# A change to a kernel

A Trainium2 kernel in Tile. Each change is traced through the code before it is run; then its result is given, and at the end why.

## The inputs

From the reference program:

~~~python
D_MODEL = 1024
BATCH = 1
SEQ = 256
DEPTH = 1
HEAD_DIM = 64
FOX_HEADS = 8
FOX_WIDTH = FOX_HEADS * HEAD_DIM
DIFF_HEADS = 4
DIFF_QK_WIDTH = DIFF_HEADS * 2 * HEAD_DIM
DIFF_V_DIM = 2 * HEAD_DIM
DIFF_V_WIDTH = DIFF_HEADS * DIFF_V_DIM
IN_WIDTH = 3 * FOX_WIDTH + FOX_HEADS + 2 * DIFF_QK_WIDTH + DIFF_V_WIDTH + 2 * D_MODEL
MEM_LEN = 256
CROSS_HEADS = 4
CROSS_WIDTH = CROSS_HEADS * HEAD_DIM
N_GROUPS = 4
EXPERTS_PER_GROUP = 8
N_EXPERTS = N_GROUPS * EXPERTS_PER_GROUP
TOP_K = 2
D_FF_EXPERT = 512
MOE_BLOCK = 256
Q_BLOCK = 128
ROPE_THETA = 10000.0
NORM_EPS = 1e-6
SUBLN_EPS = 1e-5
FGATE_BIAS_INIT = 3.0
DEPTH_2 = 2
CTX_LEN = 256
GRID_W = 64
N_MOD = 9
D_FF = 2816
EPS = 1e-6
A_HEADS = 4
A_HEAD_DIM = 128
A_WIDTH = A_HEADS * A_HEAD_DIM
MLSTM_CHUNK = 128
CONV_W = 3
B_GROUPS = 4
B_GROUP_DIM = 128
B_WIDTH = B_GROUPS * B_GROUP_DIM
SGU_CHUNK = 128
EVEN_IN = 4 * A_WIDTH + 4 * A_HEADS + 2 * B_WIDTH
EVEN_MIX = A_WIDTH + B_WIDTH
C_HEADS = 16
C_KV_HEADS = 4
def setup_inputs(seed=0):
    out = dict(first_inputs(seed))
    for name, value in second_inputs(seed + 1).items():
        if name != "x":
            out[name + "_2"] = value
    return out
def setup_inputs(seed=0):
    import zlib
    import numpy as np
    out = dict(_drawn_inputs(seed))
    spreads = {}
    factors = {'lambda_k1': 8.0,
     'lambda_q2': 8.0,
     'g_diff_sub': 3.488,
     'g_cross': 8.0,
     'g_mem': 8.0,
     'b_group': 32.344,
     'b_expert': 46.104,
     'g_final': 2.71,
     'mlstm_norm_2': 28.962,
     'sgu_norm_2': 23.516,
     'sgu_b_2': 11.827,
     'attn_sink_2': 200.0,
     'g_ffn': 8.0,
     'odd_w_out_2': 2.967}
    for name, (base, spread) in spreads.items():
        noise = np.random.default_rng([zlib.crc32(name.encode()), seed]).standard_normal(out[name].shape)
        drawn = base * np.exp(spread * noise) if base else spread * noise
        out[name] = __import__('jax').numpy.asarray(drawn.astype(out[name].dtype))
    for name, factor in factors.items():
        out[name] = (out[name] * factor).astype(out[name].dtype)
    return out
~~~

## The kernel

This version passes the check below. Parts that the changes do not touch are left out, as marked.

~~~python
import itertools
import math
from contextlib import ExitStack
import numpy as np
import concourse.bass as bass
import concourse.tile as tile
from concourse import mybir
from concourse._compat import with_exitstack
F32 = mybir.dt.float32
F32R = mybir.dt.float32r
BF16 = mybir.dt.bfloat16
I32 = mybir.dt.int32
AF = mybir.ActivationFunctionType
OP = mybir.AluOpType
AX = mybir.AxisListType
PSUM = bass.MemoryType.PSUM
D = 1024
KC = 8
T = 256
NEG = -1.0e30
BIG = 3.0e38
C_IDENT, C_UINC, C_ONES, C_LINC, C_USTR = 0, 128, 256, 384, 512
C_FOLD, C_IOTA, C_DIV4, C_MOD4 = 640, 672, 928, 960
C_PCOL, C_PM32, C_INVF, C_SGN, C_REV, C_SEL, C_N = 992, 993, 994, 995, 996, 1124, 1132
X_LOW, X_UP, X_ROPE, X_AX = 0, 1, 2, 3
ADA_TAGS = ("raw", "k4", "raw", "xh", "k4", "raw", "xl", "k4")
LOW = dict(f=(0, 1), b=(1, 1))
HALVES = (slice(0, 64), slice(64, 128))
ROUNDS = [list(range(4 * r, min(4 * r + 4, 22))) for r in range(6)]
class X2:
    def __init__(self, h, l):
        self.h, self.l = h, l
class Eng:
    def __init__(self, K, real, key):
        self.K, self.real, self.key = K, real, key
    def __getattr__(self, name):
        f = getattr(self.real, name)
        def call(*args, **kw):
            K = self.K
            if K.stream is not None:
                K.tc.cur_priority = K.stream.priority()
            r = f(*args, **kw)
            K.link(self.key, r)
            return r
        return call
class Engines:
    def __init__(self, K, nc):
        for key in ("tensor", "vector", "scalar", "gpsimd", "sync"):
            setattr(self, key, Eng(K, getattr(nc, key), key))
class Stream:
    def __init__(self, K, es, name, bufs, ps_bufs, unit):
        self.K, self.name, self.bufs = K, name, bufs
        self.pool = es.enter_context(K.tc.tile_pool(name=name, bufs=1))
        self.pp = es.enter_context(K.tc.tile_pool(name=name + "p", bufs=ps_bufs, space=PSUM))
        self.n = self.ada = self.lows = 0
        self.sq = None
        self.pool_low = LOW.get(name)
        self.unit = unit
        self.chain, self.side = {}, {}
        self.seg(0, 1)
    def seg(self, start, slope):
        self.start, self.slope, self.done = start, slope, 0.0
    def priority(self):
        return self.K.p0 + 10000000 + int(1000 * (self.start + self.slope * self.done))
    def low(self, nc):
        self.lows += 1
        return nc.gpsimd if self.pool_low and self.lows % self.pool_low[1] < self.pool_low[0] else nc.vector
    def t(self, tag, shape, dt=F32):
        self.n += 1
        return self.pool.tile(shape, dt, tag=tag, bufs=self.bufs[tag], name=f"{self.name}{tag}{self.n}")
    def ps(self, shape, dt=F32):
        self.n += 1
        return self.pp.tile(shape, dt, tag="ps", name=f"{self.name}ps{self.n}")
class Kern:
    def __init__(self, tc, I, dbg=None):
        self.tc, self.real, self.I, self.dbg = tc, tc.nc, I, dbg
        self.nc = Engines(self, tc.nc)
        self.cur = self.stream = None
        self.p0 = tc.cur_priority
        self.after = {}
    def link(self, key, r):
        if self.cur is None:
            return
        for prev in (self.cur.get(key), self.after.pop(key, None)):
            if prev is None:
                continue
            self.tc.add_manual_dep(
                r.ins, prev, mybir.DependencyInfo(mybir.DependencyClass.NoSync, mybir.DependencyReason.DATA),
                reason="stream order")
        self.cur[key] = r.ins.name
    def mm(self, out, lhsT, rhs, start, stop, **kw):
        self.nc.tensor.matmul(out, lhsT, rhs, start=start, stop=stop, **kw)
        if self.stream is not None:
            n = 1
            for d in rhs.shape[1:]:
                n *= d
            passes = 4 if rhs.dtype == F32 else 1
            self.stream.done += n * passes / 2400 * (min(out.shape[0], 128) / 128 if out.shape[0] == 32 else 1)
    def mm3(self, out, ah, al, bh, bl, start, stop):
        self.mm(out, ah, bh, start, False)
        self.mm(out, ah, bl, False, False)
        self.mm(out, al, bh, False, stop)
    def load(self, S, src):
        raw = S.t("raw", [128, S.unit])
        self.nc.sync.dma_start(raw, src)
        return raw
    def pair(self, S, src):
        if S.unit == 2048:
            raw = self.load(S, src)
            return raw[:, :1024], raw[:, 1024:]
        return [self.load(S, src[:, i * 1024:(i + 1) * 1024]) for i in range(2)]
    def misc(self, S, tag, shape, src, dt=F32):
        t = S.t(tag, shape, dt)
        self.real.gpsimd.dma_start(t, src)
        return t
    def split(self, S, src, n):
        keep, self.cur = self.cur, (S.side if self.cur is not None else None)
        h = S.t("sph", [128, n], F32R)
        l = S.t("spl", [128, n], F32R)
        self.nc.scalar.activation(h, src, AF.Copy)
        S.low(self.nc).tensor_tensor(l, src, h.bitcast(F32), op=OP.subtract)
        self.cur = keep
        return h, l
    def split_to(self, h, l, src, scale=None):
        nc = self.nc
        if scale is None:
            nc.scalar.activation(h, src, AF.Copy)
            nc.vector.tensor_tensor(l, src, h.bitcast(F32), op=OP.subtract)
        else:
            nc.scalar.activation(h, src, AF.Copy, scale=scale)
            nc.vector.scalar_tensor_tensor(l, src, scale, h.bitcast(F32), op0=OP.mult, op1=OP.subtract)
    def proj_f(self, S, raw, nk, X, out, k0=0, start=True, stop=True):
        for a in range(0, nk, 4):
            m = min(4, nk - a)
            h, l = self.split(S, raw[:, a * 128:(a + m) * 128], m * 128)
            for i in range(m):
                k = a + i
                self.mm3(out, h[:, i * 128:(i + 1) * 128], l[:, i * 128:(i + 1) * 128],
                         X.h[k0 + k], X.l[k0 + k], start and k == 0, stop and k == nk - 1)
    def proj_t(self, S, srcs, X, n, out2):
        k = 0
        for raw in (r for src in srcs for r in self.pair(S, src)):
            for a in range(0, 1024, 512):
                h, l = self.split(S, raw[:, a:a + 512], 512)
                for i in range(512 // n):
                    hs, ls = h[:, i * n:(i + 1) * n], l[:, i * n:(i + 1) * n]
                    for b in range(2):
                        s = slice(b * 128, (b + 1) * 128)
                        self.mm3(out2[b], X.h[k][:, s], X.l[k][:, s], hs, ls, k == 0, k == KC - 1)
                    k += 1
    def newton(self, S, src, n, scale, eps):
        nc = self.nc
        v, y, t = S.t("c", [128, n]), S.t("c", [128, n]), S.t("c", [128, n])
        nc.vector.tensor_scalar(v, src, scale, eps, op0=OP.mult, op1=OP.add)
        nc.vector.tensor_scalar(t.bitcast(I32), v.bitcast(I32), 1, None, op0=OP.arith_shift_right)
        nc.vector.tensor_scalar(y.bitcast(I32), t.bitcast(I32), -1.0, float(0x5F3759DF), op0=OP.mult, op1=OP.add)
        u = None
        if n == 2:
            u = S.t("c", [128, n])
            nc.vector.tensor_scalar(u, src, -0.5 * scale, -0.5 * eps, op0=OP.mult, op1=OP.add)
        for _ in range(3):
            if n == 2:
                for i in range(2):
                    nc.vector.scalar_tensor_tensor(t[:, i:i + 1], y[:, i:i + 1], u[:, i:i + 1], y[:, i:i + 1],
                                                   op0=OP.mult, op1=OP.mult)
            else:
                nc.vector.scalar_tensor_tensor(t, y, -0.5, y, op0=OP.mult, op1=OP.mult)
                nc.vector.tensor_tensor(t, t, v, op=OP.mult)
            nc.vector.scalar_tensor_tensor(y, t, 1.5, y, op0=OP.add, op1=OP.mult)
        return y
    def bcast(self, S, cols, n, out):
        d = S.t("k2" if n > 2 else "k1", [128, n, 128])
        self.nc.vector.tensor_tensor(d, self.ident[:, None, :].to_broadcast([128, n, 128]),
                                     cols[:, :, None].to_broadcast([128, n, 128]), op=OP.mult)
        self.mm(out, self.ones, d.rearrange("p a b -> p (a b)"), True, True)
    def sumsq_f(self, S, chunks, out):
        last = len(chunks) - 1
        for c, ap in enumerate(chunks):
            sq = S.t("k1", [128, T])
            self.nc.scalar.activation(sq, ap, AF.Square)
            for b in range(2):
                self.mm(out[:, b:b + 1], sq[:, b * 128:(b + 1) * 128], self.ones[:, 0:1],
                        c == 0 and b == 0, c == last, skip_group_check=True)
    def squares(self, S, res, d):
        nc = self.nc
        for e in [d - 2] * (d > 0) + [d] * (d == 6):
            sq = S.t("k2", [128, 2, T])
            if e == 6:
                for i in range(2):
                    nc.scalar.activation(sq[:, i], res[:, e + i], AF.Square)
                S.sq = [S.sq[:, 0], sq[:, 0], sq[:, 1]]
                continue
            nc.scalar.activation(sq, res[:, e:e + 2], AF.Square)
            if e == 0:
                S.sq = sq
            elif e == 2:
                nc.gpsimd.tensor_tensor(S.sq, S.sq, sq, op=OP.add)
            else:
                nc.vector.tensor_tensor(S.sq, S.sq, sq, op=OP.add)
                nc.vector.tensor_tensor(S.sq[:, 0], S.sq[:, 0], S.sq[:, 1], op=OP.add)
    def rstd_bcast(self, S, chunks, eps):
        st = S.ps([128, 512])
        if S.sq is not None:
            for i, sq in enumerate(S.sq):
                for b in range(2):
                    self.mm(st[:, b:b + 1], sq[:, b * 128:(b + 1) * 128], self.ones[:, 0:1], i == 0 and b == 0, i == 2,
                            skip_group_check=True)
            S.sq = None
        else:
            self.sumsq_f(S, chunks, st)
        r = self.newton(S, st[:, 0:2], 2, 1.0 / (128 * len(chunks)), eps)
        bc = S.ps([128, 512])
        self.bcast(S, r, 2, bc[:, :T])
        return bc[:, :T]
    def head_rstd(self, S, y, eps):
        st = S.ps([128, 512])
        for c in range(4):
            sq = S.t("k1", [128, T])
            self.nc.scalar.activation(sq, y[:, c], AF.Square)
            for b in range(2):
                self.mm(st[:, 2 * c + b:2 * c + b + 1], sq[:, b * 128:(b + 1) * 128], self.ones[:, 0:1], True, True)
        return self.newton(S, st[:, 0:8], 8, 1.0 / 128, eps)
    def head_bcast(self, S, rstd):
        for u in range(2):
            bc = S.ps([128, 512])
            self.bcast(S, rstd[:, 4 * u:4 * u + 4], 4, bc)
            for i in range(2):
                yield bc[:, i * T:(i + 1) * T]
    def split_all(self, S, chunks, scale=None):
        xh = S.t("xh", [128, KC, T], F32R)
        xl = S.t("xl", [128, KC, T], F32R)
        for c in range(KC):
            self.split_to(xh[:, c], xl[:, c], chunks[c], scale)
        return X2([xh[:, c] for c in range(KC)], [xl[:, c] for c in range(KC)])
    def out_proj(self, S, src, X, res, gate):
        nc = self.nc
        for u in range(4):
            raw = self.pair(S, src[u])
            p = S.ps([128, 2, T])
            for i in range(2):
                self.proj_f(S, raw[i], KC, X, p[:, i])
            if gate is None:
                nc.vector.tensor_tensor(res[:, 2 * u:2 * u + 2], res[:, 2 * u:2 * u + 2], p, op=OP.add)
            else:
                self.update(res, p, gate, 2 * u)
            self.squares(S, res, 2 * u)
    def update(self, res, p, gate, d):
        for i in range(2):
            self.nc.vector.scalar_tensor_tensor(res[:, d + i], p[:, i], gate[:, d + i:d + i + 1], res[:, d + i],
                                                op0=OP.mult, op1=OP.add)
    def norm(self, S, res, g, shift=None, eps=1e-6, tag=None):
        nc = self.nc
        bc = self.rstd_bcast(S, res, eps)
        if tag is None:
            xh, xl = S.t("xh", [128, KC, T], F32R), S.t("xl", [128, KC, T], F32R)
            X = X2([xh[:, c] for c in range(KC)], [xl[:, c] for c in range(KC)])
        else:
            hh, ll = ([S.t(tag, [128, 4, T], F32R) for _ in range(2)] for _ in range(2))
            X = X2([hh[c // 4][:, c % 4] for c in range(KC)], [ll[c // 4][:, c % 4] for c in range(KC)])
# ... lines 260 to 273 left out
    def gated(self, S, src, n, out=None):
        nc = self.nc
        tag = "k1" if n <= 256 else "k2"
        t = S.t(tag, [128, n])
        nc.scalar.activation(t, src, AF.Tanh, scale=0.5)
        a = out if out is not None else S.t(tag, [128, n])
        nc.vector.scalar_tensor_tensor(a, t, 1.0, src, op0=OP.add, op1=OP.mult)
        return a
    def ffn(self, S, res, X, l, j, gate, other=()):
        nc = self.nc
        w_in, w_out = self.I["ffn_in"], self.I["ffn_out"]
        hh, hl = {}, {}
        tiles = {}
        def gate_up(f):
            raw = self.pair(S, w_in[l, j, f])
            if f == 0:
                p = [S.ps([128, 512])[:, :T] for _ in range(2)]
                for k0 in range(0, KC, 4):
                    w = [self.split(S, raw[s][:, k0 * 128:(k0 + 4) * 128], 512) for s in range(2)]
                    for k in range(4):
                        for s in range(2):
                            q = slice(k * 128, (k + 1) * 128)
                            self.mm3(p[s], w[s][0][:, q], w[s][1][:, q], X.h[k0 + k], X.l[k0 + k],
                                     k0 + k == 0, k0 + k == KC - 1)
            else:
                p = S.ps([128, 2, T])
                p = [p[:, 0], p[:, 1]]
                for s in range(2):
                    self.proj_f(S, raw[s], KC, X, p[s])
            a = self.gated(S, p[0], T)
            h = S.t("k1", [128, T])
            nc.vector.scalar_tensor_tensor(h, a, 0.5, p[1], op0=OP.mult, op1=OP.mult)
            if f % 2 == 0:
                tiles[f // 2] = S.t("k4", [128, 2, 2, T], F32R)
            th = tiles[f // 2]
            hh[f], hl[f] = th[:, f % 2, 0], th[:, f % 2, 1]
            self.split_to(hh[f], hl[f], h)
        def down(r):
            fs = ROUNDS[r]
            n = len(fs)
            p = None
            for u in range(n // 2):
                raw = self.pair(S, w_out[l, j, 2 * r + u])
                for a in range(4):
                    wh, wl = self.split(S, raw[a // 2][:, (a % 2) * 512:(a % 2) * 512 + 512], 512)
                    for dd in range(4 // n):
                        d = (u * 4 + a) * 4 // n + dd
                        if d % 2 == 0:
                            p = S.ps([128, 2, T])
                        for i, f in enumerate(fs):
                            q = slice((dd * n + i) * 128, (dd * n + i + 1) * 128)
                            self.mm3(p[:, d % 2], wh[:, q], wl[:, q], hh[f], hl[f], i == 0, i == n - 1)
                        if d % 2 == 1:
                            self.update(res, p, gate, d - 1)
                            if r == len(ROUNDS) - 1:
                                self.squares(S, res, d - 1)
        done = 0
        for r, fs in enumerate(ROUNDS):
            ahead = fs[-1] + 2 if r < len(ROUNDS) - 2 else 22
            while done < ahead:
                gate_up(done)
                done += 1
                for _ in itertools.islice(other, 2):
                    pass
            down(r)
    def mods_col(self, l, m, r):
        return self.mods[:, l, m, r, :]
    def ada(self, S, l, ms, tags):
        nc = self.nc
        for m in ms:
            p = S.ps([128, 512])
            for k in range(KC):
                tag = tags[S.ada % len(tags)]
                S.ada += 1
                raw = S.t(tag, [128, 1024])
# ... lines 349 to 359 left out
            if m in (1, 4, 7):
                nc.vector.tensor_scalar(out, out, 1.0, None, op0=OP.add)
            elif m in (2, 8):
                nc.vector.tensor_scalar(out, out, 0.5, None, op0=OP.mult)
            yield
    def logsig(self, S, z, shape):
        nc = self.nc
        def tile():
            t = S.t("c", [128, 16])
            if len(shape) == 2:
                return t.rearrange("p (a b) -> p a b", b=shape[1])
            return t.rearrange("p (a b c) -> p a b c", b=shape[1], c=shape[2])
        e, r, t2, q = (tile() for _ in range(4))
        nc.scalar.activation(e, z, AF.Abs)
        nc.scalar.activation(e, e, AF.Exp, scale=-1.0)
# ... lines 375 to 381 left out
        nc.vector.scalar_tensor_tensor(q, q, 1.0, e, op0=OP.add, op1=OP.mult)
        nc.vector.tensor_scalar(r, z, 0.0, None, op0=OP.min)
        nc.vector.scalar_tensor_tensor(r, q, -2.0, r, op0=OP.mult, op1=OP.add)
        return r
    def gates(self, S, src, n, X, bias, out):
        w = self.misc(S, "wg", [128, KC * n], src)
        h, l = S.t("wg", [128, KC * n], F32R), S.t("wg", [128, KC * n], F32R)
        self.split_to(h, l, w)
        p = S.ps([128, 512])
        for b in range(2):
            t = slice(b * 128, (b + 1) * 128)
            for k in range(KC):
                q = slice(k * n, (k + 1) * n)
                self.mm3(p[:, b * n:(b + 1) * n], X.h[k][:, t], X.l[k][:, t], h[:, q], l[:, q], k == 0, k == KC - 1)
        self.nc.vector.tensor_tensor(out, p[:, 0:2 * n].rearrange("p (b n) -> p b n", b=2),
                                     bias[:, None, :].to_broadcast([128, 2, n]), op=OP.add)
    def doubled(self, S):
        t = S.t("c72", [128, 2, 72])
        self.nc.vector.memset(t, 0.0)
        return t, t[:, :, 0:8], t[:, :, 64:72]
    def rows_hl(self, p, R):
        self.nc.scalar.activation(R, p, AF.Copy)
        self.nc.vector.tensor_tensor(R[64:72], p[64:72], R[64:72].bitcast(F32), op=OP.subtract)
    def softmax(self, S, ps, nks):
        nc = self.nc
        n = len(ps)
        nm, sm = S.t("c", [128, n, 2]), S.t("c", [128, n, 2])
        P = [S.t("k2", [128, 2, T]) for _ in range(n)]
        for i, p in enumerate(ps):
            if nks[0] == nks[1]:
                nc.vector.tensor_reduce(nm[:, i], p, axis=AX.X, op=OP.max, negate=True)
            else:
                for b, nk in enumerate(nks):
                    nc.vector.tensor_reduce(nm[:, i, b:b + 1], p[:, b, :nk], axis=AX.X, op=OP.max, negate=True)
            for b, nk in enumerate(nks):
                nc.scalar.activation(P[i][:, b, :nk], p[:, b, :nk], AF.Exp, bias=nm[:, i, b:b + 1],
# ... lines 418 to 420 left out
    def scaled(self, P, r, nks):
        for b, nk in enumerate(nks):
            self.nc.vector.tensor_scalar(P[:, b, :nk], P[:, b, :nk], r[:, b:b + 1], None, op0=OP.mult)
    def rope_tables(self, S):
# ... lines 425 to 434 left out
        lim = 3.1415925
        nc.vector.tensor_scalar(a, a, lim, -lim, op0=OP.min, op1=OP.max)
        rt = S.t("rope", [128, 2, T])
        h = S.t("k1", [128, T])
        nc.scalar.activation(h, a, AF.Sin, scale=0.5)
# ... lines 440 to 444 left out
    def rope(self, S, p, out, cos, sin, perm, scale):
        nc = self.nc
        q = S.t("k1", [128, T])
        nc.scalar.activation(q, p, AF.Copy, scale=scale)
        p2 = S.ps([128, 512])
        self.mm(p2[:, :T], perm, q, True, True)
        t = S.t("k1", [128, T])
        nc.vector.tensor_tensor(t, p2[:, :T], sin, op=OP.mult)
        nc.vector.tensor_tensor(out, q, cos, op=OP.mult)
        nc.vector.tensor_tensor(out, out, t, op=OP.add)
    def first_block(self, S):
        nc, I = self.nc, self.I
        xres = self.xres
        ident = self.ident
        X = self.norm(S, [xres[:, c] for c in range(KC)], self.gains[:, 0])
        mx = self.norm(S, [self.mem[c // 4][:, c % 4] for c in range(KC)], self.gains[:, 2], tag="k4")
        rt = self.rope_tables(S)
        z = S.t("c", [128, 2, 8])
        self.gates(S, I["w_fl"], 8, X, self.small["b_fgate"], z)
        ls = self.logsig(S, z, (2, 8))
        def values(src):
            p2 = [S.ps([128, 512]) for _ in range(2)]
            self.proj_t(S, [src[u] for u in range(2)], X, 512, p2)
            v = S.t("k4", [128, 2, 512])
            for b in range(2):
                nc.scalar.activation(v[:, b], p2[b], AF.Copy)
            return v
# ... lines 472 to 482 left out
        CK = (128, 256)
        def causal(p, b):
            self.mm(p[:, b, b * 128:(b + 1) * 128], self.ident_b, self.low_b, False, b == 1, skip_group_check=True)
        perm = self.misc(S, "ld", [128, 128], I["mats"][:, X_ROPE])
        def queries(src, c, rope):
            raw = self.pair(S, src[c])
            p = S.ps([128, 2, T])
            out = []
# ... lines 491 to 501 left out
        kc, vc = self.kcx, self.vcx
        raw = self.pair(S, I["w_ck"])
        p = S.ps([128, 2, T])
        for n in range(2):
# ... lines 506 to 509 left out
        for b in range(2):
            nc.vector.tensor_copy(vc[:, b], p2[b][:, :T])
        yah, yal = S.t("k4", [128, 4, T], F32R), S.t("k4", [128, 4, T], F32R)
        for c in range(4):
            q, k = qk
# ... lines 515 to 531 left out
            PT = S.t("k4", [128, 2, 2, T])
# ... lines 533 to 544 left out
        vd = values(I["w_dv"])
        yd = S.t("k4", [128, 4, T])
        for c in range(4):
            q, k = qk
# ... lines 549 to 561 left out
            for b, nk in enumerate(CK):
                A = S.t("k1", [128, T])
# ... lines 564 to 568 left out
            AT = S.t("k2", [128, 2, T])
# ... lines 570 to 583 left out
        def branch_gates(n):
            p = S.ps([128, 2, T])
            ts = []
            raw = self.pair(S, I["w_g"][n])
            for s in range(2):
                self.proj_f(S, raw[s], KC, X, p[:, s])
            for s in range(2):
                t = S.t("k1", [128, T])
                nc.scalar.activation(t, p[:, s], AF.Tanh, scale=0.5)
                ts.append(t)
            return ts
        rstd = self.head_rstd(S, yd, 1e-5)
        ahead = branch_gates(0)
        ybh, ybl = S.t("k4", [128, 4, T], F32R), S.t("k4", [128, 4, T], F32R)
        for c, bc in enumerate(self.head_bcast(S, rstd)):
            nc.vector.scalar_tensor_tensor(yd[:, c], yd[:, c], self.gdiff, bc, op0=OP.mult, op1=OP.mult)
# ... lines 600 to 602 left out
        XA = X2([yah[:, i] for i in range(4)], [yal[:, i] for i in range(4)])
        XB = X2([ybh[:, i] for i in range(4)], [ybl[:, i] for i in range(4)])
        mg = [S.t("k4", [128, 4, T]) for _ in range(2)]
        for n in range(8):
            ts = ahead if n == 0 else branch_gates(n)
            if n % 2 == 0:
                rb = self.load(S, I["w_br"][n // 2])
# ... lines 610 to 616 left out
        M = self.split_all(S, [mg[n // 4][:, n % 4] for n in range(8)], 0.5)
        self.out_proj(S, I["w_out"], M, xres, None)
        if self.dbg:
            self.dbg("x1", xres)
        X = self.norm(S, [xres[:, c] for c in range(KC)], self.gains[:, 1])
        raw = self.pair(S, I["w_cq"])
        q = S.t("k2", [128, 2, T])
        p = S.ps([128, 2, T])
        for n in range(2):
            self.proj_f(S, raw[n], KC, X, p[:, n])
        nc.scalar.activation(q, p, AF.Copy, scale=0.125)
        yy = S.t("k4", [128, 2, 2, T], F32R)
        ps = {}
        def scores(c):
            pp = [S.ps([128, 2, T]) for _ in range(2)]
            for b in range(2):
                for s, rows in enumerate(HALVES):
                    self.mm(pp[s][:, b], q[rows, c, b * 128:(b + 1) * 128], kc[rows, c], True, True)
            return pp
# ... lines 636 to 641 left out
        for c in range(2):
            PT = S.t("k4", [128, 2, 2, T])
# ... lines 644 to 658 left out
        Y = X2([yy[:, 0, 0], yy[:, 1, 0]], [yy[:, 0, 1], yy[:, 1, 1]])
        raw = self.load(S, I["w_co"])
# ... lines 661 to 668 left out
    def moe(self, S):
        nc, I, tc = self.nc, self.I, self.tc
        xres = self.xres
        n32 = [S.t("k4", [128, 4, T]) for _ in range(2)]
        keep = [n32[c // 4][:, c % 4] for c in range(KC)]
        bc = self.rstd_bcast(S, [xres[:, c] for c in range(KC)], 1e-6)
# ... lines 675 to 684 left out
        for b in range(2):
            for a in range(2):
# ... lines 687 to 690 left out
                self.split_to(hm[b][0][:, a * 512:(a + 1) * 512], hm[b][1][:, a * 512:(a + 1) * 512], pt)
        scratch = S.t("k4", [128, 1024])
        used = [0]
        def ct(n):
            used[0] += n
            return scratch[:, used[0] - n:used[0]]
# ... lines 697 to 699 left out
        L = ct(72).rearrange("p (b n) -> p b n", b=2)
        tt(L, p[:, :72].rearrange("p (b n) -> p b n", b=2),
           self.small["b_route"][:, None, :].to_broadcast([128, 2, 36]), op=OP.add)
        def first_max(src, n, fill):
            m, i1 = S.t("c", [128, 2]), S.t("c", [128, 2])
            eq, oh = ct(2 * n).rearrange("p (b n) -> p b n", b=2), ct(2 * n).rearrange("p (b n) -> p b n", b=2)
            io = iota[:, None, :n].to_broadcast([128, 2, n])
            red(m, src, axis=AX.X, op=OP.max)
            tt(eq, src, m[:, :, None].to_broadcast([128, 2, n]), op=OP.is_equal)
            ts(eq, eq, -fill, fill, op0=OP.mult, op1=OP.add)
            tt(eq, eq, io, op=OP.add)
            red(i1, eq, axis=AX.X, op=OP.min)
            tt(oh, io, i1[:, :, None].to_broadcast([128, 2, n]), op=OP.is_equal)
            return m, oh
        G = L[:, :, 0:4]
# ... lines 715 to 740 left out
        A = ct(64).rearrange("p (b n) -> p b n", b=2)
# ... lines 742 to 770 left out
        def onehot(base, n, b, shift=None):
            d = S.t("c", [128, 2])
            if shift is None:
                ts(d, dest[:, :, b], -float(base), None, op0=OP.add)
            else:
                tt(d, dest[:, :, b], shift.to_broadcast([128, 2]), op=OP.subtract)
            o, f = S.t("k1", [128, n], F32R), S.t("k1", [128, n])
            ts(f, iota[:, :n], d[:, 0:1], None, op0=OP.is_equal)
            stt(o, iota[:, :n], d[:, 1:2], f, op0=OP.is_equal, op1=OP.add)
            return o
        def scatter(slot):
            s = S.t("k1", [128, T])
            s2 = S.t("k1", [128, T])
            stt(s, rows[:, 0, 0], slot, rows[:, 1, 0], op0=OP.is_equal, op1=OP.mult)
            stt(s2, rows[:, 0, 1], slot, rows[:, 1, 1], op0=OP.is_equal, op1=OP.mult)
            tt(s, s, s2, op=OP.add)
            return s
        def combine(Y, s):
            for d in range(0, KC, 2):
                p = S.ps([128, 2, T])
                for i in range(2):
                    self.mm(p[:, i], Y[:, (d + i) * 128:(d + i + 1) * 128], s, True, True)
                nc.vector.tensor_tensor(xres[:, d:d + 2], xres[:, d:d + 2], p, op=OP.add)
        wg, wu, wd = I["w_eg"], I["w_eu"], I["w_ed"]
        def gather(pair):
            P = [onehot(256 * pair, 256, b) for b in range(2)]
            xg = [S.t("k4", [128, 4, T]) for _ in range(2)]
            for k in range(0, KC, 2):
                p = S.ps([128, 2, T])
                for i in range(2):
                    q = slice((k + i) * 128, (k + i + 1) * 128)
                    for b in range(2):
                        self.mm(p[:, i], hm[b][0][:, q], P[b], b == 0, False)
                        self.mm(p[:, i], hm[b][1][:, q], P[b], False, b == 1)
                nc.scalar.activation(xg[k // 4][:, k % 4:k % 4 + 2], p, AF.Copy)
            return xg
# ... lines 807 to 819 left out
        def experts_out(grp, a):
# ... lines 821 to 832 left out
            Y = S.t("k4", [128, 1024])
# ... lines 834 to 852 left out
        for a, src in enumerate((dest, w)):
# ... lines 854 to 864 left out
        def spill(e, j):
            def units(wt, u):
                return wt[bass.ds(e, 1), u:u + 4, :, bass.ds(j, 1)].rearrange("a k p b n -> p (a k) (b n)")
            P = [onehot(None, 32, b, base) for b in range(2)]
# ... lines 869 to 908 left out
            Y = S.t("k4", [128, 1024])
# ... lines 910 to 931 left out
    def conv_silu(self, S, p, n, scale, out):
        nc = self.nc
        w = self.conv
        x = S.t("k1", [128, T])
        nc.scalar.activation(x, p, AF.Copy, scale=w[:, 1, n:n + 1])
        nc.vector.scalar_tensor_tensor(x[:, 1:], p[:, :T - 1], w[:, 0, n:n + 1], x[:, 1:], op0=OP.mult, op1=OP.add)
        nc.vector.scalar_tensor_tensor(x[:, :T - 1], p[:, 1:], w[:, 2, n:n + 1], x[:, :T - 1],
                                       op0=OP.mult, op1=OP.add)
        t = S.t("k1", [128, T])
        nc.scalar.activation(t, x, AF.Tanh, scale=0.5)
        nc.vector.tensor_scalar(x, x, 0.5 * scale, None, op0=OP.mult)
        nc.vector.scalar_tensor_tensor(out, t, 1.0, x, op0=OP.add, op1=OP.mult)
    def gelu(self, S, src, n, out):
        nc = self.nc
        tag = "k1" if n <= 256 else "k2"
        s, x = S.t(tag, [128, n]), S.t(tag, [128, n])
        nc.scalar.activation(s, src, AF.Square)
        nc.scalar.activation(x, src, AF.Copy, scale=0.5)
        nc.vector.tensor_scalar(s, s, 0.044715, 1.0, op0=OP.mult, op1=OP.add)
        nc.vector.tensor_tensor(s, s, src, op=OP.mult)
        nc.scalar.activation(s, s, AF.Tanh, scale=math.sqrt(2.0 / math.pi))
        nc.vector.scalar_tensor_tensor(out, s, 1.0, x, op0=OP.add, op1=OP.mult)
    def even(self, S, res, X, gate, r):
        nc, I = self.nc, self.I
# ... lines 956 to 979 left out
        B = S.t("gc", [128, 2, 2, 4])
# ... lines 981 to 992 left out
        R = self.ctx_r if r == 1 else S.t("rope", [128, T], F32R)[:72]
# ... lines 994 to 1005 left out
        M = [mix[i // 4][:, i % 4] for i in range(8)]
        def project(h):
            raw = self.pair(S, I["e_qk"][h])
            p = S.ps([128, 2, T])
            for s in range(2):
                self.proj_f(S, raw[s], KC, X, p[:, s])
            q, k = S.t("q1", [128, T]), S.t("q1", [128, T])
            self.conv_silu(S, p[:, 0], h, 1.0, q)
            self.conv_silu(S, p[:, 1], 4 + h, 128.0 ** -0.5, k)
            if r == 1:
                self.real.gpsimd.dma_start(self.d_k[:, h], k)
                return q, None, k
            return q, self.misc(S, "ld", [128, T], self.d_k[:, h]), k
# ... lines 1019 to 1100 left out
        def attend(h, ws):
            ph = S.ps([128, 512])
            for b in range(2):
# ... lines 1104 to 1106 left out
                AT = S.t("k2", [128, nb * 128])
# ... lines 1108 to 1116 left out
        def out_gates(u):
            raw = self.pair(S, I["e_o"][u])
            p = S.ps([128, 2, T])
            for i in range(2):
                self.proj_f(S, raw[i], KC, X, p[:, i])
            t = S.t("k2", [128, 2, T])
            nc.scalar.activation(t, p, AF.Tanh, scale=0.5)
            return t
# ... lines 1125 to 1137 left out
    def odd_kv(self, S, X, k, v, rope):
        nc, I = self.nc, self.I
        raw = self.pair(S, I["o_k"])
        p = S.ps([128, 2, T])
        for n in range(2):
# ... lines 1143 to 1152 left out
    def odd(self, S, S2, res, X, gate):
        nc, I = self.nc, self.I
# ... lines 1155 to 1163 left out
        def project(u):
            raw = self.pair(S, I["o_q"][u] if u >= 0 else I["o_k"])
            pq[u] = S.ps([128, 2, T])
            for i in range(2):
                self.proj_f(S, raw[i], KC, X, pq[u][:, i])
        def turn(u):
            p = pq.pop(u)
            for i in range(2):
                q = S.t("q1", [128, T]) if u >= 0 else k[:, i]
                self.rope(S, p[:, i], q, *rope, 0.125 if u >= 0 else 1.0)
                qs[2 * u + i] = q
        def values():
            p = [S.ps([128, 512]) for _ in range(2)]
            self.proj_t(S, [I["o_v"]], X, T, [q[:, :T] for q in p])
            for b in range(2):
                nc.scalar.activation(v[:, b], p[b][:, :T], AF.Copy)
        def scores(n):
            j, b = n // 2, n % 2
            c = j // 4
            P = S2.t("k4", [128, 2, 512])
# ... lines 1184 to 1190 left out
            for s, pq in enumerate(pqs):
                self.mm(pq[:, o:o + 128], self.ident_b, self.up_b if b else self.low_b, False, True)
                nc.vector.tensor_reduce(nm[:, s:s + 1], pq, axis=AX.X, op=OP.max, negate=True)
            nc.vector.scalar_tensor_tensor(nm, sink, -1.0, nm, op0=OP.mult, op1=OP.min)
            nc.vector.tensor_tensor(sk, sink, nm, op=OP.add)
            for s in range(2):
# ... lines 1197 to 1199 left out
        def shares(P, sm, sk):
            nc.vector.tensor_tensor(sm, sm, sk, op=OP.add)
            nc.vector.reciprocal(sm, sm)
            nc.scalar.activation(P[:, 0], P[:, 0], AF.Copy, scale=sm[:, 0:1])
            nc.vector.tensor_scalar(P[:, 1], P[:, 1], sm[:, 1:2], None, op0=OP.mult)
        def flip(P, PT, b):
            pts = [S2.ps([128, 4, 128]) for _ in range(2)]
            for s in range(2):
                for i in range(4):
                    nc.tensor.transpose(pts[s][:, i], P[:, s, i * 128:(i + 1) * 128], self.ident)
            nc.vector.tensor_copy(PT[0][:, :, b * 128:(b + 1) * 128], pts[0])
            nc.scalar.activation(PT[1][:, :, b * 128:(b + 1) * 128], pts[1], AF.Copy)
# ... lines 1212 to 1216 left out
        P = {0: scores(0), 1: scores(1)}
# ... lines 1218 to 1220 left out
        for n in range(16):
            j, b = n // 2, n % 2
            if b == 0:
                PT = [S.t("k4", [128, 4, T]) for _ in range(2)]
# ... lines 1225 to 1227 left out
            if n < 14:
                P[n + 2] = scores(n + 2)
            if n % 4 == 2 and n < 10:
                project(n // 4 + 2)
            if n % 4 == 3 and n < 11:
                turn(n // 4 + 2)
            if b == 0:
# ... lines 1235 to 1242 left out
        Y = self.split_all(S, [y[:, j] for j in range(KC)])
        self.out_proj(S, I["o_out"], Y, res, gate)
    def modulated(self, S, res, l, m, r):
        return self.norm(S, [res[:, c] for c in range(KC)], self.mods_col(l, m + 1, r), shift=self.mods_col(l, m, r))
    def setup(self, S, es):
        nc, tc, I = self.nc, self.tc, self.I
        cp = es.enter_context(tc.tile_pool(name="cst", bufs=1))
        sp = self.real.sync
        def const(name, shape, src, dt=F32):
            t = cp.tile(shape, dt, name=name)
            self.real.gpsimd.dma_start(t, src)
            return t
        def first(name, shape, src):
            t = cp.tile(shape, F32, name=name)
            sp.dma_start(t, src)
            return t
# ... lines 1259 to 1263 left out
        self.ones = self.cst[:, C_ONES:C_ONES + 128]
        self.mem = [S.t("k4", [128, 4, T]) for _ in range(2)]
        for i in range(2):
            sp.dma_start(self.mem[i], I["mem"][i])
        mb = cp.tile([128, 3, 128], BF16, name="maskb")
# ... lines 1269 to 1272 left out
        sl = cp.tile([128, 8], F32R, name="sel")
# ... lines 1274 to 1276 left out
        def small(name, n, parts=128):
            t = cp.tile([128, n], F32, name="s_" + name)
            src = I[name]
            self.real.gpsimd.dma_start(t[:parts], src if parts == src.shape[0] else src.to_broadcast([parts, n]))
            self.small[name] = t[:parts]
# ... lines 1282 to 1285 left out
        pr, sm = S.t("q1", [128, 2, 64]), cp.tile([128, 4], F32, name="lams")
# ... lines 1287 to 1296 left out
        self.kcx = cp.tile([128, 2, T], F32, name="kcx")
        self.vcx = cp.tile([128, 2, T], F32, name="vcx")
        self.ctx_lf = cp.tile([128, 2, 2, 4], F32, name="ctxlf")
        self.ctx_r = cp.tile([128, T], F32R, name="ctxr")[:72]
        self.ctx_m = cp.tile([128, 1], F32, name="ctxm")[:64]
        self.mods = cp.tile([128, 2, 9, 2, 8], F32, name="mods")
        ct = cp.tile([128, 8, 2], F32, name="ctan")
        nc.scalar.activation(ct, cc, AF.Tanh, scale=0.5)
        nc.vector.scalar_tensor_tensor(ct, ct, 1.0, cc, op0=OP.add, op1=OP.mult)
        self.sc = cp.tile([128, 8, 32], F32, name="scol")
# ... lines 1307 to 1316 left out
        self.d_k = self.dram.tile([128, 4, T], F32, name="dk")
        self.d_v = self.dram.tile([128, 2, 512], F32, name="dv")
        self.d_kc = self.dram.tile([128, 2, T], F32, name="dkc")
        self.d_vc = self.dram.tile([128, 2, T], F32, name="dvc")
SEG = dict(first=(-5000, 1), ada=(0, 0), c0a=(300, 1.25), c0b=(530, 1.3), c0c=(680, 1.3), ada1=(950, 3), c1a=(1050, 3.4),
           route=(-5000, 1), moe=(375, 2.6), tok=(1050, 1.38))
@with_exitstack
def kernel_body(ctx: ExitStack, tc: tile.TileContext, I, out, dbg=None, stop=None):
    K = Kern(tc, I, dbg)
    nc = K.nc
    fore = Stream(K, ctx, "f", dict(raw=3, sph=3, spl=3, xh=1, xl=1, k1=7, k2=4, k4=6, c=16, q1=4, dg=2,
                                    ld=1, dst=6, wg=3, gc=5, c72=1, rope=1), 5, 2048)
    back = Stream(K, ctx, "b", dict(raw=3, sph=3, spl=3, xh=1, xl=1, k1=5, k2=4, k4=3, c=16, q1=2, wg=3, gc=4, c72=1),
                  3, 1024)
    K.dram = ctx.enter_context(tc.tile_pool(name="dram", bufs=1, space=bass.MemoryType.DRAM))
    K.setup(fore, ctx)
    def context():
# ... lines 1334 to 1339 left out
        X = K.modulated(back, c, 0, 0, 1)
# ... lines 1341 to 1344 left out
        X = K.modulated(back, c, 0, 3, 1)
# ... lines 1346 to 1349 left out
        X = K.modulated(back, c, 0, 6, 1)
# ... lines 1351 to 1353 left out
    def context_last():
# ... lines 1355 to 1357 left out
        X = K.modulated(back, c, 1, 0, 1)
# ... lines 1359 to 1361 left out
        X = K.modulated(back, c, 1, 3, 1)
# ... lines 1363 to 1366 left out
    def tokens(l):
        x = K.xres
        X = K.modulated(fore, x, l, 0, 0)
# ... lines 1370 to 1372 left out
        X = K.modulated(fore, x, l, 3, 0)
# ... lines 1374 to 1379 left out
        X = K.modulated(fore, x, l, 6, 0)
# ... lines 1381 to 1406 left out
def _units(w):
    k, n = w.shape
    return w.reshape(k // 128, 128, n // 128, 128).transpose(2, 1, 0, 3).reshape(n // 128, 128, k)
def _rows(w, n):
    per = 2048 // n
    return w.reshape(-1, per, 128, n).transpose(0, 2, 1, 3).reshape(-1, 128, 2048)
def _pairs(a, b=None):
    if b is None:
        a, b = a[0::2], a[1::2]
    return np.concatenate([a, b], -1)
def _cols(v):
    v = v.reshape(v.shape[:-1] + (-1, 128))
    return np.moveaxis(v, -1, 0)
def _feature(x):
    return x.T.reshape(8, 128, 256).transpose(1, 0, 2)
def _consts():
    c = np.zeros((128, C_N), np.float32)
# ... lines 1424 to 1441 left out
def _mats():
    i, j = np.arange(128)[:, None], np.arange(128)[None, :]
    return np.stack([np.where(j <= i, 0.0, NEG), np.where(j >= i, 0.0, NEG), (i ^ 32) == j, (i ^ 1) == j],
                    1).astype(np.float32)
def _axial():
    inv = np.float32(10000.0) ** (-np.arange(16, dtype=np.float32) / np.float32(16))
    t = np.arange(256)
    ang = np.concatenate([(t // 64).astype(np.float32)[:, None] * inv, (t % 64).astype(np.float32)[:, None] * inv], 1)
    f = (np.arange(128) % 64) // 2
    a = np.zeros((128, 2, 256), np.float32)
    a[:, 0] = np.cos(ang.astype(np.float64))[:, f].T
    a[:, 1] = np.sin(ang.astype(np.float64))[:, f].T * np.where(np.arange(128) % 2 == 0, -1.0, 1.0)[:, None]
    return a
def _arrays(i):
    w_in, L = i["w_in"][0], {}
# ... lines 1457 to 1460 left out
    L["ctx"] = _feature(i["ctx_2"][0])
    L["positions"] = i["positions"].reshape(1, 256)
    L["gains"] = _cols(np.stack([i["g_mix"][0], i["g_cross"][0], i["g_mem"][0], i["g_ffn"][0], i["g_final"],
                                 i["final_norm_2"]]))
    L["b_fgate"] = i["b_fgate"].reshape(1, 8)
    L["b_route"] = np.concatenate([i["b_group"], i["b_expert"]], 1)
    L["lam"] = np.concatenate([i["lambda_q1"], i["lambda_k1"], i["lambda_q2"], i["lambda_k2"]], 1)
    L["g_diff"] = i["g_diff_sub"].reshape(128, 1)
    L["w_f"] = _pairs(_units(w_in[:, 0:512]), _units(w_in[:, 512:1024]))
    L["w_fv"] = _rows(w_in[:, 1024:1536], 512)
    L["w_fl"] = w_in[:, 1536:1544].reshape(8, 128, 8).transpose(1, 0, 2).reshape(128, 64)
    L["w_d"] = _pairs(_units(w_in[:, 1544:2056]), _units(w_in[:, 2056:2568]))
    L["w_dv"] = _rows(w_in[:, 2568:3080], 512)
    L["w_g"] = _pairs(_units(w_in[:, 3080:4104]), _units(w_in[:, 4104:5128]))
    L["w_br"] = _pairs(_pairs(_units(i["w_branch_a"][0]), _units(i["w_branch_b"][0])))
    L["w_out"] = _pairs(_units(i["w_out"][0]))
    L["w_cq"] = _pairs(_units(i["w_cq"][0]))[0]
    L["w_ck"], L["w_cv"] = _pairs(_units(i["w_ckv"][0][:, :256]))[0], _rows(i["w_ckv"][0][:, 256:], 256)[0]
    L["w_co"] = _units(i["w_co"][0]).transpose(1, 0, 2).reshape(128, 2048)
    L["w_route"] = np.concatenate([i["w_group"][0], i["w_expert"][0]], 1).reshape(8, 128, 36).transpose(1, 0, 2)
    for n, k in (("w_eg", "w_exp_gate"), ("w_eu", "w_exp_up")):
        L[n] = i[k][0].reshape(8, 4, 8, 128, 512).transpose(0, 2, 3, 1, 4)
    L["w_ed"] = i["w_exp_down"][0].reshape(8, 4, 4, 128, 2, 512).transpose(0, 2, 4, 3, 1, 5).reshape(8, 8, 128, 4, 512)
    L["c2"] = np.stack([i["c_2"][0], i["c_ctx_2"]], 1).reshape(8, 128, 2).transpose(1, 0, 2)
    L["ada_w"] = i["ada_w_2"].reshape(2, 4, 2, 128, 9, 1024).transpose(0, 4, 1, 3, 2, 5).reshape(2, 9, 4, 128, 2048)
    L["ada_b"] = _cols(i["ada_b_2"].reshape(2, 9, 1024))
    L["ffn_in"] = np.stack([np.stack([_pairs(_units(w[:, :2816]), _units(w[:, 2816:])) for w in a])
                            for a in i["ffn_w_in_2"]])
    fo = i["ffn_w_out_2"].reshape(2, 2, 22, 128, 8, 128)
    a = fo[:, :, :20].reshape(2, 2, 5, 4, 128, 2, 4, 128).transpose(0, 1, 2, 5, 4, 6, 3, 7).reshape(2, 2, 10, 128, 2048)
    b = fo[:, :, 20:].transpose(0, 1, 3, 4, 2, 5).reshape(2, 2, 1, 128, 2048)
    L["ffn_out"] = np.concatenate([a, b], 2)
    ew = i["even_w_in_2"][0]
    L["e_qk"] = _pairs(_units(ew[:, :512]), _units(ew[:, 512:1024]))
    L["e_v"] = _rows(ew[:, 1024:1536], 512)
    L["e_o"] = _pairs(_units(ew[:, 1536:2048]))
    L["e_g"] = ew[:, 2048:2064].reshape(8, 128, 16).transpose(1, 0, 2).reshape(128, 128)
    L["e_u"] = _pairs(_units(ew[:, 2064:2576]))
    L["e_sv"] = _rows(ew[:, 2576:3088], 512)
    eo = i["even_w_out_2"][0]
    L["e_out"] = _pairs(_units(np.concatenate([eo[512:], eo[:512]])))
    L["conv"] = _cols(i["mlstm_conv_2"][0])
    L["gate_b"] = i["mlstm_gate_b_2"][0].reshape(1, 16)
    L["mnorm"] = i["mlstm_norm_2"][0].T
    L["sgu_n"] = i["sgu_norm_2"][0].reshape(4, 128).T
    L["wsT"] = i["sgu_ws_2"][0].transpose(2, 0, 1)
    L["sgu_b"] = i["sgu_b_2"][0].reshape(1, 512)
    ow = i["odd_w_qkv_2"][0]
    order = np.array([4 * (2 * c + s) + k for c in range(2) for k in range(4) for s in range(2)])
    L["o_q"] = _pairs(_units(ow[:, :1024].reshape(1024, 16, 64)[:, order].reshape(1024, 1024)))
    L["o_k"] = _pairs(_units(ow[:, 1024:1280]))[0]
    L["o_v"] = _rows(ow[:, 1280:1536], 256)[0]
    L["o_out"] = _pairs(_units(i["odd_w_out_2"][0].reshape(16, 64, 1024)[order].reshape(1024, 1024)))
    L["sink"] = i["attn_sink_2"][:, order]
    return {k: np.ascontiguousarray(v) for k, v in L.items()}
def kernel(**inputs):
# ... lines 1517 to 1520 left out
    I = {k: nc.dram_tensor(f"in_{k}_dram", a.shape, mybir.dt.from_np(a.dtype), kind="ExternalInput").ap()
         for k, a in arrays.items()}
    out = nc.dram_tensor("out_0_dram", (128, KC, T), F32, kind="ExternalOutput").ap()
# ... lines 1524 to 1526 left out
    y = r.results[0]["out_0_dram"]
    return np.ascontiguousarray(y.transpose(1, 0, 2).reshape(1024, 256).T).reshape(1, 256, 1024)
~~~

## The check

Each version is built for the chip and then run in the instruction-level simulator with its race detector on. The run must end, and the outputs must be finite and agree with the reference within bounds. A version can fail by a data race, a semaphore race, a deadlock, NaN or inf, wrong values, a read of memory that it has not written, or a refusal by the build. The simulator fills memory that was never written with NaN and refuses most reads of bytes that still belong to an earlier tile. Tile gives a tile its slot at its first write; tiles of one tag take their slots in the order in which the code first writes them, while other ready work may be reordered; a deadlock over slots is found when the kernel is built.

## Change 1, to the kernel above

~~~diff
--- before.py
+++ after.py
@@ -26,7 +26,7 @@
 ADA_TAGS = ("raw", "k4", "raw", "xh", "k4", "raw", "xl", "k4")
 LOW = dict(f=(0, 1), b=(1, 1))
 HALVES = (slice(0, 64), slice(64, 128))
-ROUNDS = [list(range(4 * r, min(4 * r + 4, 22))) for r in range(6)]
+ROUNDS = [[0, 1]] + [list(range(f, f + 4)) for f in range(2, 22, 4)]
 class X2:
     def __init__(self, h, l):
         self.h, self.l = h, l
@@ -154,18 +154,9 @@
         nc.vector.tensor_scalar(v, src, scale, eps, op0=OP.mult, op1=OP.add)
         nc.vector.tensor_scalar(t.bitcast(I32), v.bitcast(I32), 1, None, op0=OP.arith_shift_right)
         nc.vector.tensor_scalar(y.bitcast(I32), t.bitcast(I32), -1.0, float(0x5F3759DF), op0=OP.mult, op1=OP.add)
-        u = None
-        if n == 2:
-            u = S.t("c", [128, n])
-            nc.vector.tensor_scalar(u, src, -0.5 * scale, -0.5 * eps, op0=OP.mult, op1=OP.add)
         for _ in range(3):
-            if n == 2:
-                for i in range(2):
-                    nc.vector.scalar_tensor_tensor(t[:, i:i + 1], y[:, i:i + 1], u[:, i:i + 1], y[:, i:i + 1],
-                                                   op0=OP.mult, op1=OP.mult)
-            else:
-                nc.vector.scalar_tensor_tensor(t, y, -0.5, y, op0=OP.mult, op1=OP.mult)
-                nc.vector.tensor_tensor(t, t, v, op=OP.mult)
+            nc.vector.scalar_tensor_tensor(t, y, -0.5, y, op0=OP.mult, op1=OP.mult)
+            nc.vector.tensor_tensor(t, t, v, op=OP.mult)
             nc.vector.scalar_tensor_tensor(y, t, 1.5, y, op0=OP.add, op1=OP.mult)
         return y
     def bcast(self, S, cols, n, out):
@@ -193,11 +184,10 @@
             nc.scalar.activation(sq, res[:, e:e + 2], AF.Square)
             if e == 0:
                 S.sq = sq
-            elif e == 2:
+            else:
                 nc.gpsimd.tensor_tensor(S.sq, S.sq, sq, op=OP.add)
-            else:
-                nc.vector.tensor_tensor(S.sq, S.sq, sq, op=OP.add)
-                nc.vector.tensor_tensor(S.sq[:, 0], S.sq[:, 0], S.sq[:, 1], op=OP.add)
+                if e == 4:
+                    nc.vector.tensor_tensor(S.sq[:, 0], S.sq[:, 0], S.sq[:, 1], op=OP.add)
     def rstd_bcast(self, S, chunks, eps):
         st = S.ps([128, 512])
         if S.sq is not None:
@@ -313,7 +303,7 @@
             n = len(fs)
             p = None
             for u in range(n // 2):
-                raw = self.pair(S, w_out[l, j, 2 * r + u])
+                raw = self.pair(S, w_out[l, j, max(2 * r - 1, 0) + u])
                 for a in range(4):
                     wh, wl = self.split(S, raw[a // 2][:, (a % 2) * 512:(a % 2) * 512 + 512], 512)
                     for dd in range(4 // n):
@@ -329,7 +319,7 @@
                                 self.squares(S, res, d - 1)
         done = 0
         for r, fs in enumerate(ROUNDS):
-            ahead = fs[-1] + 2 if r < len(ROUNDS) - 2 else 22
+            ahead = 22 if r >= len(ROUNDS) - (2 if S.bufs["k4"] > 3 else 1) else fs[-1] + 2
             while done < ahead:
                 gate_up(done)
                 done += 1
@@ -1487,9 +1477,9 @@
     L["ffn_in"] = np.stack([np.stack([_pairs(_units(w[:, :2816]), _units(w[:, 2816:])) for w in a])
                             for a in i["ffn_w_in_2"]])
     fo = i["ffn_w_out_2"].reshape(2, 2, 22, 128, 8, 128)
-    a = fo[:, :, :20].reshape(2, 2, 5, 4, 128, 2, 4, 128).transpose(0, 1, 2, 5, 4, 6, 3, 7).reshape(2, 2, 10, 128, 2048)
-    b = fo[:, :, 20:].transpose(0, 1, 3, 4, 2, 5).reshape(2, 2, 1, 128, 2048)
-    L["ffn_out"] = np.concatenate([a, b], 2)
+    a = fo[:, :, 2:].reshape(2, 2, 5, 4, 128, 2, 4, 128).transpose(0, 1, 2, 5, 4, 6, 3, 7).reshape(2, 2, 10, 128, 2048)
+    b = fo[:, :, :2].transpose(0, 1, 3, 4, 2, 5).reshape(2, 2, 1, 128, 2048)
+    L["ffn_out"] = np.concatenate([b, a], 2)
     ew = i["even_w_in_2"][0]
     L["e_qk"] = _pairs(_units(ew[:, :512]), _units(ew[:, 512:1024]))
     L["e_v"] = _rows(ew[:, 1024:1536], 512)
~~~

### Trace

1. Hunks in order.
 - `ROUNDS` becomes [0,1], then [2..5], [6..9], [10..13], [14..17], [18..21]. There are still six rounds, and the short one moves to the front.
 - `newton` loses tile `u` (tag `c`) and the n == 2 branch. All n now use two VectorE instructions on `t`, `y`, `v`.
 - `squares` moves the e == 4 add on `S.sq` from VectorE to GpSimd. The fold of half 1 into half 0 stays on VectorE.
 - `down` indexes `w_out` by `max(2 * r - 1, 0) + u`.
 - `ahead` depends on `S.bufs["k4"]` (f: 6, b: 3).
 - `_arrays` builds `ffn_out` with the short unit first.

2. Does the packed array match the new rounds? `fo` is (2,2,22,128,8,128).
 - `fo[:, :, 2:]` holds 20 f-chunks, so `reshape(2, 2, 5, 4, 128, 2, 4, 128)` fits: 5 groups, 4 f, p, 2 halves, 4 d, 128. The transpose gives (group, half, p, d, f, col), hence 10 units of [128, 2048].
 - `fo[:, :, :2]` becomes (p, d 8, f 2, col), one unit of 2048.
 - `np.concatenate([b, a], 2)` puts the short unit at 0 and group g, half h at 1 + 2g + h.

3. Indices in `down`.
 - r = 0: n = 2, u in {0}, unit max(-1,0)+0 = 0.
 - r = 1: n = 4, units 1 and 2, group 0, f = 2..5.
 - r = 3: units 5 and 6, group 2, f = 10..13.
 - r = 5: units 9 and 10, group 4, f = 18..21; the last unit is 10 of 11.

 No index leaves the array, and every group meets its own f.

4. Columns within a unit.
 - For n = 2, `d = (u * 4 + a) * 4 // n + dd` gives 2a + dd. The column of (d, i) is d*256 + i*128, which within the 512-wide slice a is (dd*2 + i)*128, exactly `q`.
 - For n = 4, d = 4u + a, dd is 0 only, and `q` is i*128.
 - In both cases d runs 0..7, `p` is allocated at even d and updated at odd d. The weights are right.

5. The last round now has n = 4. Does `squares` still see finished pairs? `if r == len(ROUNDS) - 1` fires after `update(res, p, gate, d - 1)` at d = 1, 3, 5, 7, so it is called with 0, 2, 4, 6. Each pair of `res` has taken its sixth and final contribution by then, since all earlier rounds were emitted before. The e list is empty, [0], [2], [4, 6], as before.

6. Is every hh/hl written before `down` reads it? Back stream, 3 slots, so `22` applies only from r >= 5.
 - r = 0: ahead 3, gate_up 0,1,2; down reads 0,1.
 - r = 1: ahead 7, gate_up 3..6; down reads 2..5.
 - r = 2: ahead 11. r = 3: ahead 15.
 - r = 4: ahead 19, gate_up 15..18; down reads 14..17.
 - r = 5: ahead 22, gate_up 19,20,21; down reads 18..21.

 Each f is covered, and `done` ends at 22. Fore is the same except r = 4, ahead 22, then nothing at r = 5.

7. Could the k4 slots deadlock in back? Tile index is f // 2.
 - Before down(0): tiles 0, 1.
 - Before down(1): tiles 1, 2, 3. Tile 3 is first written in gate_up(6), after down(0), tile 0's last reader, was emitted; three live.
 - Before down(2): 3, 4, 5. Tiles 1 and 2 ended in down(1).
 - Before down(3): 5, 6, 7. Before down(4): 7, 8, 9.
 - Before down(5): 9, 10.

 The peak is 3 of 3. Had back used the 22 at r = 4, tiles 7, 8, 9, 10 would be four; the condition `S.bufs["k4"] > 3` prevents that. The earlier schedule also peaked at three (0, 1, 2 before its down(0)).

8. Fore at r = 4 holds tiles 7, 8, 9, 10, one more than the earlier peak of three, out of 6 slots. Two remain for anything interleaved through `other`. `ada` takes `raw = S.t(tag, [128, 1024])` per k, a transient staging tile; its following lines and its callers are left out. Whether `tokens` holds further k4 tiles across `ffn` is also not printed. In the printed lines `xres` is a persistent residual, X sits in `xh`/`xl`, and the attention tiles end before `norm`. Nothing shown fills three other slots.

9. `other`, where a call passes one, still advances at most two steps per gate_up, 22 gate_ups in total, so the number of advances per call is unchanged. Only their position relative to `down` shifts.

10. `newton` for n = 2: v = src*scale + eps; t = (y * -0.5) * y; t = t * v; y = (t + 1.5) * y, which is y(1.5 - 0.5 v y²). The old `u` equalled -0.5 v, so the iteration is the same up to rounding. `v` is written by the first `tensor_scalar` before any use and is [128, n] like t and y. Three `c` tiles out of 16 stay live. `src` in PSUM is now read once. All new operands are SBUF fp32 with one start partition, so the Trainium skill's hazard of two VectorE inputs in different quadrants does not arise.

11. `squares` at e == 4: ScalarE writes `sq`, `nc.gpsimd.tensor_tensor(S.sq, S.sq, sq, op=OP.add)` runs, then VectorE folds. `S.sq` and `sq` are `k2` SBUF tiles of [128, 2, T], so the skill's ban on GpSimd touching PSUM is respected. The preceding GpSimd add (e == 2) wrote the same `S.sq`: in these two adds each Q7 core serves partitions 16k..16k+15, so a core reads only its own output, but the order between the two comes from Tile's wait on the tracked tile. The Pool-to-VectorE read-after-write lies on the same tracked tile, for which Tile emits the semaphore.

12. Could the chain order form a cycle? `link` ties each engine's instructions in emission order; in back, `split`'s low half runs on GpSimd under `S.side`, a separate chain also in emission order. The added Pool instruction depends only on earlier ScalarE and Pool work. The fold precedes e == 6, where `S.sq` becomes `[S.sq[:, 0], sq[:, 0], sq[:, 1]]`; `rstd_bcast` reads those three with i == 2 closing the group. At most three of four k2 slots are live here.

13. Weighing: index, layout, coverage, slots and arithmetic all close. The riskiest new access is the fourth live k4 tile in fore at r = 4, bounded by `k4=6`, with unseen holders in `tokens` the only residue. Back is kept at three by the `> 3` test. The forecast is that the version passes.

Verdict before the run: it passes the check (chance of passing: 91 in 100).

### Result

The version passed the check.

## Why change 1 passed

A near version deadlocked:

~~~text
DeadlockException: Deadlock detected!
Tile bk4596_3320 (needed by I-3321, InstActivation from kernel.py::42) is waiting for a slot of tag 'k4' of pool 'b' (bufs=3); all of that tag's slots are held by bk4485_2707, bk4538_3010, bk4567_3165.
Tile bps627_3482 (needed by I-3483, InstMatmult from kernel.py::42) is waiting for a slot of tag 'ps' of pool 'bp' (bufs=3); all of that tag's slots are held by bps599_3327, bps615_3408, bps620_3443.
Tile braw648_3624 (needed by I-3625, InstDMACopy from kernel.py::42) is waiting for a slot of tag 'raw' of pool 'b' (bufs=3); all of that tag's slots are held by braw624_3476, braw635_3548, braw636_3550.
[cut]
~~~

From that version to this one:

~~~diff
--- before.py
+++ after.py
@@ -320,5 +320,5 @@
         done = 0
         for r, fs in enumerate(ROUNDS):
-            ahead = 22 if fs[-1] > 16 or fs[-1] > 12 and S.bufs["k4"] > 3 else fs[-1] + 2
+            ahead = 22 if r >= len(ROUNDS) - (2 if S.bufs["k4"] > 3 else 1) else fs[-1] + 2
             while done < ahead:
                 gate_up(done)
~~~

The tightest place is tag `k4` of the back stream: 3 slots, with one tile per two hidden chunks. With rounds ending at 1, 5, 9, 13, 17 and 21, `ahead = 22 if r >= len(ROUNDS) - (2 if S.bufs["k4"] > 3 else 1) else fs[-1] + 2` gives back 19 at r = 4. `gate_up` then stops at f = 18, with tiles 7, 8 and 9 live. f = 20, which opens tile 10, is emitted only after `down(4)`, the last reader of tiles 7 and 8.

The near version's `fs[-1] > 16` is true at 17, so back took 22 at r = 4. `gate_up(20)` then wanted tile 10 while 7, 8 and 9 were held, and the `down(4)` that frees 7 and 8 came later in the stream order set by `link`. The message fits: `bk4596_3320` waits with bufs=3 and all three slots held. That these are tiles 10 and 7, 8, 9 is likely; the message gives no chunk numbers. The `raw` wait is a likely consequence. The rule, in-order first writes and a finite slot count, comes from the check's text and the code. The build found the deadlock, so no program reached a chip.

The trace in hindsight. The forecast was right. Step 7 decided it: it counted back's live tiles round by round, peak 3 of 3, and predicted that 22 at r = 4 would need tiles 7, 8, 9 and 10, which the near version's message bears out. Step 8 rests partly on left-out lines of `tokens` and `ada`: fore holds four tiles of 6 at r = 4. The result settles that doubt for this build. A simulator pass settles nothing about the chip, including the GpSimd ordering in step 11; that was not run on one.

To carry over. When a change shifts round boundaries in a loop that produces ahead of its consumer, recount for each stream the tiles live before each consumer call against that stream's `bufs`, using the real last index of every round in the look-ahead condition.
